# A change to a kernel

A Trainium2 kernel in raw Bass. Each change is traced through the code before it is run; then its result is given, and at the end why.

## The inputs

From the reference program:

~~~python
D_MODEL = 2048
BATCH = 1
SEQ = 256
DEPTH = 1
MIX_WIDTH = D_MODEL
ATTN_WIDTH = MIX_WIDTH // 2
SSM_WIDTH = MIX_WIDTH - ATTN_WIDTH
ATTN_HEAD_DIM = 128
ATTN_HEADS = ATTN_WIDTH // ATTN_HEAD_DIM
MOBA_BLOCK = 256
MOBA_TOPK = 3
Q_CHUNK = 32
SSM_HEAD_DIM = 64
SSM_HEADS = SSM_WIDTH // SSM_HEAD_DIM
SSM_GROUPS = 2
SSM_HEADS_PER_GROUP = SSM_HEADS // SSM_GROUPS
SSM_STATE = 128
SSM_CONV = 4
SSD_CHUNK = 128
XBC_WIDTH = SSM_WIDTH + 2 * SSM_GROUPS * SSM_STATE
IN_COLS = 3 * ATTN_WIDTH + SSM_WIDTH + XBC_WIDTH + SSM_HEADS
SPLIT_POINTS = (ATTN_WIDTH, 2 * ATTN_WIDTH, 3 * ATTN_WIDTH,
                3 * ATTN_WIDTH + SSM_WIDTH, 3 * ATTN_WIDTH + SSM_WIDTH + XBC_WIDTH)
D_FF = 5632
FFN_CONV = 3
EPS = 1e-6
N_META = 16
CONV_W = D_MODEL // 2
N_CONV_GROUPS = 16
CONV_K = 3
RWKV_W = D_MODEL // 2
HEAD_N = 64
N_RWKV_HEADS = RWKV_W // HEAD_N
DECAY_LORA = 96
AAA_LORA = 96
GATE_LORA = 256
FFN_K = 3
RMS_EPS = 1e-6
GN_EPS = 64e-5
DECAY_SCALE = math.exp(-0.5)
def setup_inputs(seed=0):
    out = dict(first_inputs(seed))
    for name, value in second_inputs(seed + 1).items():
        if name != "x":
            out[name + "_2"] = value
    return out
def setup_inputs(seed=0):
    import zlib
    import numpy as np
    out = dict(_drawn_inputs(seed))
    spreads = {}
    factors = {'q_norm_w': 8.0,
     'k_norm_w': 8.0,
     'ssm_norm_w': 3.129,
     'norm2_w': 3.046,
     'ffn_conv_b': 3.011,
     'w_decay_up_2': 126.365,
     'a_up_2': 4.12,
     'a0_2': 3.118,
     'k_k_2': 200.0,
     'k_a_2': 8.184,
     'ln_x_w_2': 200.0,
     'ln_x_b_2': 200.0,
     'meta_tokens_2': 3.142,
     'g_pre_mix_2': 4.021,
     'r_k_2': 7.415,
     'g_post_mix_2': 7.663,
     'g_pre_ffn_2': 5.379,
     'g_post_ffn_2': 7.916,
     'w0_2': 8.0}
    for name, (base, spread) in spreads.items():
        noise = np.random.default_rng([zlib.crc32(name.encode()), seed]).standard_normal(out[name].shape)
        drawn = base * np.exp(spread * noise) if base else spread * noise
        out[name] = __import__('jax').numpy.asarray(drawn.astype(out[name].dtype))
    for name, factor in factors.items():
        out[name] = (out[name] * factor).astype(out[name].dtype)
    return out
~~~

## The kernel

This version passes the check below. Parts that the changes do not touch are left out, as marked.

~~~python
import math
from contextlib import ExitStack
import concourse.bass as bass
from concourse import mybir
ALU = mybir.AluOpType
ACT = mybir.ActivationFunctionType
F32 = mybir.dt.float32
F32R = mybir.dt.float32r
AX_X = mybir.AxisListType.X
P = 128
BIG = 1.0e30
class Semaphores:
# ... lines 13 to 18 left out
class Tally:
    def __init__(self, sem, names, start=0):
        self.sem, self.names, self.start = sem, names.split(), start
    def at(self, name, again=0):
        return self.sem, again * len(self.names) + (self.start + self.names.index(name) + 1)
# ... lines 24 to 37 left out
):
    _, SEQ, D = x.shape
# ... lines 40 to 50 left out
    CH = 128
    DFF = w_down.shape[1]
# ... lines 53 to 58 left out
    RB = 96
    RC = 32
# ... lines 61 to 74 left out
    S = Semaphores(nc)
# ... lines 76 to 82 left out
    RBT, RKT, STATE = ("rbt0", "rbt1"), ("rkt0", "rkt1"), ("state0_2", "state1_2")
# ... lines 84 to 92 left out
    def norm_at(name, what, n):
        before = int(name[1]) if what in ("sq", "add", "ss") else HI_NORMS.index(name)
# ... lines 95 to 111 left out
        at = sum(r[1] for r in rows)
# ... lines 113 to 190 left out
    both = ExitStack()
# ... lines 192 to 198 left out
    M.update(shared([
        *[(n, [4, RC], F32) for n in ("ldt", "lo", "rbt0", "rbt1", "akt", "rkt0", "rkt1", "ld", "l2", "l2t", "l4",
                                      "l4t", "l8", "p1", "p2", "p3", "p4", "lp", "pn", "tt")],
        ("rhs", [4, P], F32), ("trb", [12 * RC], F32),
        ("b_tok", [2 * P], F32), ("kv_tok", [2, 2 * P], F32), ("ru", [2, RB], F32),
        ("mt", [3, 2, 64], F32), ("state0_2", [2, 64], F32), ("state1_2", [2, 64], F32), ("t2", [2, RT], F32),
        ("ident32", [RC], F32), ("ident64", [64], F32),
        ("m_ldt", [RC], F32), ("m_lo", [RC], F32), ("m_r", [RC], F32), ("m_a", [RC], F32),
        ("m_ld", [RC], F32),
# ... lines 208 to 213 left out
    psum = nc.alloc_psum_tensor("psum", [P, 8, 512], F32)
# ... lines 215 to 221 left out
    f_rows = M["mixed"][:].rearrange("p k t -> p (k t)")[:, 0:2 * D] \
        .rearrange("p (b n) -> p b n", b=2)
    g_rows = M["squares2"][:].rearrange("p k t -> p (k t)")[:, 0:D]
    fg_last = M["ff"][:].rearrange("p k t -> p (k t)").rearrange("p (b n) -> p b n", b=2)
    sq_rows = M["conv"][:].rearrange("p k t -> p (k t)").rearrange("p (b n) -> p b n", b=4)
    def heads(kind, q):
        return Z[:, kind, 2 * q:2 * q + 2]
    def scratch(q):
        return M["low"][:, 0:2] if q else M["bonus"][:, 2:4]
    def over(ap, axis, n):
        wide = ap.unsqueeze(axis)
        shape = list(wide.shape)
        shape[axis] = n
        return wide.to_broadcast(shape)
    def four(bank, at):
        return psum[0:RB, bank, at:at + 4 * RC].rearrange("p (h t) -> p h t", t=RC)
    AT_LT, AT_L, AT_KA, AT_TB = 0, 128, 192, 128
    AT_RU, AT_MT, AT_ST, AT_Y = 0, 64, 192, 320
    STEP_BANK = 5
    def unit_rows(w):
        return w.rearrange("(j r p) n -> j p r n", r=RK, p=P)
    w_in1, w_out1, w_up1, w_dn1 = (unit_rows(w[0]) for w in (w_in, w_out, w_up, w_down))
    w_in2, w_out2, w_up2, w_dn2 = (unit_rows(w) for w in (w_in_2, w_out_2, w_gate_up_2, w_down_2))
    Q_G, K_G, V_G, Z_G, X_G, DT_G = 0, 4, 8, 12, 16, 22
    IN1_ORDER = [*range(X_G, X_G + 6), DT_G, *range(Q_G, Q_G + 4), *range(K_G, K_G + 4),
                 *range(Z_G, Z_G + 4), *range(V_G, V_G + 4)]
    IN1_UNITS = 4 * len(IN1_ORDER)
    FIRST_SLOT, END_SLOT = 12, IN1_UNITS + 16
    def in1_at(c):
        return IN1_ORDER.index(c)
    CV_FIRST = (12, 13, 17, 18, 22, 25)
    CV_TAPS = (13, 14, 18, 20, 23, 26)
    CV_SILU = [t + 3 for t in CV_TAPS]
    STEP = [42 + 3 * n for n in range(8)]
    QK = [44 + 6 * n for n in range(4)]
    SILU_Z = [65 + 4 * n for n in range(4)]
# ... lines 258 to 264 stand in the diff
    N_SLOT = PRE + STAGES
# ... lines 266 to 272 stand in the diff
            if k and at % 16 == 0:
                ends.append(n)
        assert at == 336 and len(ends) == len(LOOP_IN2)
        return table, ends
    def side_pair(n):
        return 2 if n in (0, 2) else 0
    LOOP_ROWS, GROUP_END = rows_by_slot()
    LAST_ROWS = GROUP_END[-1]
    GE = dict(zip(LOOP_IN2, GROUP_END))
    def quiet(n):
        while (n - PRE) % SLOTS != 4:
            n += 1
        return n
    def scan_begin(q):
        return PRE + 36 * (q // 2) + 6 * (q % 2)
    K_SQUARE, K_SUM, K_CLAMP, K_ROOT, R_BEGIN, BONUS, V_BEGIN = ({} for _ in range(7))
# ... lines 289 to 296 stand in the diff
            R_BEGIN[q_] = max(GE[f"r{q_}"] + 1, K_ROOT[q_] + 4)
            assert R_BEGIN[q_ - 1] + 1 < at_
        BONUS[q_] = R_BEGIN[q_] + 2
        V_BEGIN[q_] = max(GE[f"v{q_}"] + 1, R_BEGIN[q_] + 3)
        assert R_BEGIN[q_] + 1 < scan_begin(q_) and V_BEGIN[q_] + 1 < scan_begin(q_) + 5
    G_BEGIN, G_ROOT = {}, {}
    for q_ in range(3):
        G_BEGIN[q_] = max(scan_begin(q_) + 35, V_BEGIN[3] + 2 if q_ == 0 else G_ROOT[q_ - 1] + 4)
        G_ROOT[q_] = quiet(G_BEGIN[q_] + 4) if q_ < 2 else G_BEGIN[q_] + 4
    assert G_ROOT[1] + 3 <= G_BEGIN[2] and G_ROOT[2] + 1 < N_SLOT
    assert all(GE[f"h{q_}"] + 1 > scan_begin(q_) + 35 for q_ in range(2))
    def unit_end(n):
        return next(s for s, (a, b) in enumerate(LOOP_ROWS) if b >= 4 * n + 4)
    LAST_UNIT_0 = unit_end(4 * len(LOOP_IN2) - 4)
    BEFORE_LOOP = 7
    HI_SLOT = {n: unit_end(n - 4) + 1 for n in range(8, 4 * len(LOOP_IN2) + 4)}
    LO_SLOT = {n: unit_end(n - 4) + 2 for n in range(8, 4 * len(LOOP_IN2) + 4)}
    HI_SLOT[BEFORE_LOOP] = LO_SLOT[BEFORE_LOOP] = 0
    n_param_loads = {"first_params": 0, "params_landed": 0}
    with nc.Block() as block:
        @block.sync
        def _(sp):
            def load(u, slot, src, wide=256):
                if not isinstance(u, int) or u >= NSLOT:
                    sp.wait_ge(S["lo_done"], u - NSLOT + 1)
                dst = raw[:, slot].rearrange("p (r n) -> p r n", r=RK)[:, :, 0:wide]
                sp.dma_start(dst, src).then_inc(landed[slot], 16)
            def load_group(u, w, c0, wide=256):
                for j in range(4):
                    load(u + j, j, w[j][:, :, bass.ds(c0, wide)], wide)
            def half_loads(u, w, first_by_k=False, upper_first=False):
                for half in range(2):
                    by_k = first_by_k and half == 0
                    blocks = 2 * (1 - half if upper_first else half)
                    with sp.Fori(0, 4) as i:
                        for n in range(4):
# ... lines 333 to 344 left out
            def load_params(first_pack):
                for ap, count, at in rows:
                    done = 0
                    while done < count and ap is not None:
                        pack, row = divmod(at + done, P)
                        k = min(count - done, P - row)
                        if (pack == 0) == first_pack:
                            sem = "first_params" if first_pack else "params_landed"
                            sp.dma_start(M["packs"][row:row + k, pack], ap[done:done + k]) \
                                .then_inc(S[sem], 16)
                            n_param_loads[sem] += 1
                        done += k
            load_params(True)
            u = stream.unit0["in1"]
            for g in range(4):
                c0 = 256 * IN1_ORDER[0]
                load(u + g, g, w_in1[g][:, :, c0:c0 + 256])
# ... lines 362 to 383 left out
            def ffn_loads(name, w_up, w_dn, by_rows):
                u = stream.unit0[name]
                def ups(u, i):
                    for j, c0 in enumerate((0, 256, DFF, DFF + 256)):
                        load_group(u + 4 * j, w_up, c0 + 512 * i)
# ... lines 389 to 398 left out
                else:
                    for n in range(12):
                        k, j = divmod(n, 3)
                        c0 = (0, 256, DFF)[j]
                        load(u + n, n % 4, w_up[k][:, :, c0:c0 + 256])
# ... lines 404 to 415 left out
            for n, name in enumerate([*FIRST_IN2[2:], *LOOP_IN2]):
# ... lines 417 to 427 left out
        def _(pool):
# ... lines 429 to 438 left out
            h3 = halves[:].rearrange("p (b c) -> p b c", b=2)
            select(h3, h3, [[-64, 2], [0, 64]], ALU.is_ge, 0.0, 0, 1)
            select(h3, h3, [[64, 2], [0, 64]], ALU.is_ge, 0.0, 63, -1)
# ... lines 442 to 469 left out
            sk = M["scan_keep"][:].rearrange("p (c t) -> p c t", t=RC)
            pool.memset(M["scan_keep"][:], 1.0).then_inc(S["made"], 1)
            made[0] += 1
            select(sk, sk, [[0, RT // RC], [1, RC]], ALU.is_gt, 0.0, 0, 0)
            wide = M["t2"][0:RB].rearrange("p a t -> p (a t)")
            def wide_of(name):
                n = ("m_ldt", "m_lo", "m_r", "m_a", "m_ld").index(name)
                return wide[:, RB * n:RB * n + RB]
# ... lines 478 to 489 left out
            same("m_r", RC)
            beyond("m_r", ALU.is_ge, 1)
            same("m_a", RC)
# ... lines 493 to 495 left out
            same("m_lo", RC)
# ... lines 497 to 501 left out
            def fold(m, w):
                plus(m[0:RB], w[:, 0:RC], w[:, RC:2 * RC])
                plus(m[0:RB], m[0:RB], w[:, 2 * RC:RB])
            for n in ("m_ldt", "m_r", "m_a", "m_ld", "m_lo"):
                fold(M[n], wide_of(n))
            plus(M["m_lo"][0:RB, 0:RC], M["m_lo"][0:RB, 0:RC], M["m_ld"][0:RB, 0:RC], ALU.subtract)
            i32 = M["ident32"][0:RB]
            plus(i32, ident[0:RB, 0:RC], ident[0:RB, RC:2 * RC])
            plus(i32, i32, ident[0:RB, 2 * RC:RB])
# ... lines 511 to 538 left out
        def _(act):
# ... lines 540 to 588 left out
            now = [FIRST_SLOT]
            def until(slot):
                while now[0] < slot:
                    yield
# ... lines 593 to 679 left out
            def attention():
                for p in range(4):
                    for b in range(2):
                        yield from until(AT[p] + 2 + b)
                        act.wait_ge(S["at_shift"], 2 * p + b + 1)
                        for k, (lo, wide) in enumerate(((0, P), (P, 256))):
                            sc = M["scores"][:, b, lo:lo + wide]
# ... lines 687 to 710 left out
            for s in range(FIRST_SLOT, END_SLOT + 1):
                now[0] = s
# ... lines 713 to 716 left out
            for d in range(8):
# ... lines 718 to 722 left out
                elif d == 6:
# ... lines 724 to 853 left out
            def kk_root(q):
                act.wait_ge(S["kk_max"], q + 1)
# ... lines 856 to 859 left out
            uc = u + 20
# ... lines 861 to 870 left out
            hi(uc, 0)
            kk_root(0)
            hi(uc + 1, 1)
# ... lines 874 to 877 left out
            hi(uc + 2, 2)
            decay_exp(Z_K, Z_R, others, 1)
            hi(uc + 3, 3)
            decay_exp(Z_R, Z_R, others, -1)
            for n in range(4, BEFORE_LOOP):
                hi(uc + n, n % 4)
            now = [0]
            def until(slot):
                while now[0] < slot:
                    yield
# ... lines 888 to 896 left out
            def kk_roots():
                for q in range(1, 4):
                    yield from until(K_SQUARE[q])
                    kk_square(q)
                    yield from until(K_ROOT[q])
# ... lines 902 to 918 left out
            def serve():
                for n, s in HI_SLOT.items():
                    if s == now[0]:
                        hi(uc + n, n % 4)
                for steps in side:
                    next(steps, None)
                now[0] += 1
            def stage(x, i, st):
# ... lines 927 to 933 left out
                elif st == 2:
                    act.wait_ge(*dve_at("p2", i))
                    act.activation(M["l4"][0:RB], four(4, 0), ACT.Copy).then_inc(done_at, 1)
                elif st == 3:
# ... lines 938 to 942 left out
                elif st == 5:
# ... lines 944 to 947 left out
                elif st == 6:
# ... lines 949 to 952 left out
            for _ in range(PRE):
# ... lines 954 to 959 left out
            assert now[0] == N_SLOT
            for n, s in HI_SLOT.items():
                if s >= N_SLOT:
                    hi(uc + n, n % 4)
# ... lines 964 to 1059 left out
        def _(dve):
            def lo(u, slot):
                dve.wait_ge(S["hi_done"], u + 1)
                dve.tensor_tensor(w_lo[:, slot], raw[:, slot], w_hi[:, slot].bitcast(F32),
                                  ALU.subtract).then_inc(S["lo_done"], 1)
# ... lines 1065 to 1069 left out
            def leave(u_end, pair, dst, T, rows_=P, how="scaled", single=False, t0=0):
# ... lines 1071 to 1078 left out
                elif how == "added":
# ... lines 1080 to 1154 left out
            now = [FIRST_SLOT]
            def until(slot):
                while now[0] < slot:
                    yield
# ... lines 1159 to 1210 left out
            def products(n):
# ... lines 1212 to 1216 left out
                if c:
                    dve.wait_ge(S["sg_e1"], (n + 1) // 2)
                    e3 = M["cte"][:, 0].rearrange("p (h l) -> p h l", l=CH)
                    c3 = M["cte"][:, 1].rearrange("p (h l) -> p h l", l=CH)
                    dve.tensor_tensor(c3, e3, over(proj[:, 42 + hb // 2, cs], 1, 4), ALU.mult) \
# ... lines 1222 to 1361 left out
            def attention():
                dve.wait_ge(S["made"], MADE_CAUSAL)
                for p in range(4):
# ... lines 1365 to 1380 left out
                    for b in range(2):
# ... lines 1382 to 1386 left out
                        for k, (at, wide) in enumerate(((0, P), (P, 256))):
                            dve.tensor_scalar(sc[:, at:at + wide], sc[:, at:at + wide],
# ... lines 1389 to 1407 left out
            for s in range(FIRST_SLOT, END_SLOT + 1):
                now[0] = s
# ... lines 1410 to 1414 left out
            for d in range(8):
# ... lines 1416 to 1418 left out
                elif d in (5, 6):
# ... lines 1420 to 1422 left out
            def ffn(name, norm, lead, cc, vals, by_rows, ending):
# ... lines 1424 to 1520 left out
                for d in range(8):
# ... lines 1522 to 1524 left out
                    elif d == 4:
                        product(i)
                    elif d == 5:
# ... lines 1528 to 1579 left out
            for t, wide in ((kc, PAD), (kkt, PAD), (rc, PAD + SKIP)):
                dve.memset(t[:, :, 0:wide], 0.0).then_inc(S["pads"], 1)
            done = [0]
            def did(ins):
                done[0] += 1
                ins.then_inc(S["side_vector"], 1)
            def after_own():
                dve.wait_ge(S["side_vector"], done[0])
# ... lines 1588 to 1607 left out
            def kk_clamp(q):
# ... lines 1609 to 1611 left out
                dve.tensor_scalar(tmp, psum[:, b:b + 2, 0:RT], 1e-24, None, ALU.max) \
                    .then_inc(S["kk_max"], 1)
# ... lines 1614 to 1639 left out
            def r_finish(q):
# ... lines 1641 to 1650 left out
                if q < 2:
                    t = slice(2, RW) if q else slice(0, 2)
                    dve.wait_ge(S["decay_exp"], 3 * q + 3)
                    link(dve.tensor_copy(M["wc"][:, t], Z[:, Z_R, t].rearrange(
                        "p a (c t) -> p a c t", t=RC)[:, :, :, RC - 1]))
                dve.tensor_tensor(heads(Z_R, q), heads(Z_R, q), rc[:], ALU.mult) \
                    .then_inc(S["q_ready"], 1)
            def v_shift(q):
                t, tmp = heads(Z_V, q), scratch(q)
                cur, prev = t[:, :, PAD:RT], t[:, :, PAD - 1:RT - 1]
                dve.wait_ge(S["bo_sum"], q + 1)
                did(dve.tensor_tensor(tmp[:, :, 0:T2], prev, cur, ALU.subtract))
                yield
                after_own()
                for j in range(2):
                    dve.scalar_tensor_tensor(
                        out=t[:, j, PAD:RT], in0=tmp[:, j, 0:T2], scalar=col(c_mu + 16 + 2 * q + j),
                        in1=t[:, j, PAD:RT], op0=ALU.mult, op1=ALU.add).then_inc(S["v_made"], 1)
                yield
                dve.wait_ge(S["v_made"], 2 * q + 2)
                dve.tensor_tensor(bonus[:, 2 * q:2 * q + 2, PAD:RT], psum[:, 2:4, 0:T2],
                                  t[:, :, PAD:RT], ALU.mult).then_inc(S["bonus_made"], 1)
# ... lines 1673 to 1733 left out
            def mask4(name):
                m = M[name][0:RB, 0:RC]
# ... lines 1736 to 1744 left out
            uc, gc = u + 20, g0 + 5
            gate_b, gate_c = M["gate_b"], M["gate_c"]
            now = [0]
            def leave_loop(n):
                kind, q = LOOP_IN2[n][0], int(LOOP_IN2[n][1])
                v = uc + 4 * n + 4
                if kind == "k":
                    leave(v, side_pair(n), kc[:, :, PAD:RT], T2)
                elif kind == "r":
                    leave(v, side_pair(n), rc[:, :, PAD + SKIP:RT], TS, t0=SKIP)
                elif kind == "v":
                    leave(v, side_pair(n), heads(Z_V, q)[:, :, PAD:RT], T2)
                elif kind == "b":
                    if q:
                        dve.wait_ge(S["cv_done"], q)
                    leave(v, side_pair(n), gate_b[:, :, TCS], TS, t0=SKIP)
                elif kind == "c":
                    leave(v, side_pair(n), gate_c[:, :, TCS], TS, t0=SKIP)
                else:
                    dve.wait_ge(S["unit_used"], v)
                    dve.wait_ge(S["cv_step"], 7 * q + 1)
                    dve.tensor_tensor(gate_c[:, :, TCS], bank_pair(side_pair(n), TS), gate_c[:, :, TCS],
                                      ALU.mult) \
                        .then_inc(S["evicted"], 1)
            def conv_taps(q):
                y = y_conv(2 * q, 2)
                for k in range(3):
                    for p in range(2):
                        c, yp = col(c_conv2 + 8 * (2 - k) + 2 * q + p), y[:, p]
                        if k == 0:
                            dve.tensor_scalar(yp[:, TCS], gate_c[:, p, TCS], c, None, ALU.mult) \
                                .then_inc(S["cv_step"], 1)
                            continue
                        dve.wait_ge(S["cv_step"], 7 * q + 2 * k + p)
                        late = yp[:, SKIP + k:T2]
                        dve.scalar_tensor_tensor(out=late, in0=gate_c[:, p, SKIP:T2 - k], scalar=c,
                                                 in1=late, op0=ALU.mult, op1=ALU.add) \
                            .then_inc(S["cv_step"], 1)
                    yield
                dve.wait_ge(S["cv_step"], 7 * q + 7)
                dve.tensor_tensor(y[:, :, TCS], y[:, :, TCS], gate_b[:, :, TCS], ALU.mult) \
                    .then_inc(S["cv_done"], 1)
            def until(slot):
# ... lines 1788 to 1799 stand in the diff
                    yield from k_finish(q)
                    yield from until(R_BEGIN[q])
                    dve.wait_ge(S["evicted"], gc + LOOP_IN2.index(f"r{q}") + 1)
                    yield from r_finish(q)
                    yield from until(V_BEGIN[q])
                    dve.wait_ge(S["evicted"], gc + LOOP_IN2.index(f"v{q}") + 1)
                    yield from v_shift(q)
            def convs():
                for q in range(4):
                    yield from until(GE[f"c{q}"] + 1)
                    dve.wait_ge(S["evicted"], gc + LOOP_IN2.index(f"c{q}") + 1)
                    dve.tensor_tensor(gate_c[:, :, TCS], gate_c[:, :, TCS], over(rstd[:, TCS], 1, 2),
                                      ALU.mult).then_inc(S["cv_step"], 1)
                    yield from until(GE[f"h{q}"] + 1)
                    dve.wait_ge(S["evicted"], gc + LOOP_IN2.index(f"h{q}") + 1)
                    yield from conv_taps(q)
            def y_of(q):
                return heads(Z_A, q)[:, :, PAD:RT]
            def gn_centre(q):
                b = 2 if q < 3 else 4
                dve.wait_ge(S["gn_mean"], q + 1)
                dve.scalar_tensor_tensor(out=y_of(q), in0=psum[:, b:b + 2, 0:T2], scalar=-1.0 / 64,
                                         in1=y_of(q), op0=ALU.mult, op1=ALU.add) \
                    .then_inc(S["gn_centred"], 1)
            def gn_variance(q):
                b = 2 if q < 3 else 4
                dve.wait_ge(S["gn_ss"], q + 1)
                dve.tensor_scalar(M["t2"][:], psum[:, b:b + 2, 0:RT], 1.0 / 64, GN_EPS, ALU.mult,
                                  ALU.add).then_inc(S["gn_used"], 1)
            def gn_scale(q):
                dve.wait_ge(S["gn_root"], 2 * q + 2)
                link(dve.tensor_tensor(heads(Z_A, q), heads(Z_A, q), M["t2"][:], ALU.mult))
                yield
                for j in (2 * q, 2 * q + 1):
                    y = Z[:, Z_A, j]
                    link(dve.tensor_scalar(y, y, col(c_lnw + j), col(c_lnb + j), ALU.mult, ALU.add))
                yield
                dve.wait_ge(S["bonus_made"], q + 1)
                link(dve.tensor_tensor(y_of(q), y_of(q), bonus[:, 2 * q:2 * q + 2, PAD:RT], ALU.add))
            def gn_gate(q):
                b = 2 if q < 2 else 6
                dve.wait_ge(S["gate_made"], q + 1)
                dve.tensor_tensor(y_of(q), y_of(q), psum[:, b:b + 2, 0:T2], ALU.mult) \
                    .then_inc(S["gn_done"], 1)
            def group_norms():
                for q in range(3):
                    yield from until(G_BEGIN[q] + 1)
                    gn_centre(q)
                    yield from until(G_BEGIN[q] + 3)
                    gn_variance(q)
                    yield from until(G_ROOT[q] + 1)
                    yield from gn_scale(q)
                    yield
                    if q < 2:
                        gn_gate(q)
            def conv_lo(n, tiles):
                dve.wait_ge(S["mix_hi"], 4 + n)
                y = y_conv(tiles.start, tiles.stop - tiles.start)
                dve.tensor_tensor(act_lo[:, tiles, TC3], y[:, :, TC3],
                                  act_hi[:, tiles, TC3].bitcast(F32), ALU.subtract) \
                    .then_inc(S["mix_lo"], 1)
            def first_conv_lo():
                yield from until(LAST_UNIT_0 + 2)
# ... lines 1863 to 1876 stand in the diff
                pe_at, own_at, done_at = rw_pe[x].at, rw_dve[x].at, S[f"rw_vector_{x}"]
                state = M[STATE[x]]
                steps = psum[:, STEP_BANK:STEP_BANK + 3]
                if st == 0:
                    if tt == 0:
                        if i:
                            dve.wait_ge(S[f"rw_end_{x}"], i)
                        dve.memset(state[:], 0.0).then_inc(S[f"rw_s_{x}"], 1)
                    dve.wait_ge(*pe_at("scores", i))
                    masked(x, "ldt", 5, AT_LT, "m_ldt", 0)
                    masked(x, "ld", 5, AT_L, "m_ld")
                    masked(x, "lo", 5, AT_L, "m_lo")
                    masked(x, RBT[x], 5, AT_LT, "m_r", 1)
                    masked(x, "akt", 5, AT_KA, "m_a", 0)
                    masked(x, RKT[x], 5, AT_KA, "m_r", 1)
                    dve.wait_ge(*own_at("ldt", i))
                    dve.tensor_tensor(M["p1"][0:RB], M["ldt"][0:RB], over(M["ident32"][0:RB], 1, 4),
                                      ALU.add).then_inc(done_at, 1)
                elif st == 1:
                    dve.wait_ge(*pe_at("l2t", i))
                    dve.tensor_copy(M["l2"][0:RB], four(4, 0)).then_inc(done_at, 1)
                elif st == 2:
                    dve.wait_ge(*pe_at("p2m", i))
                    dve.tensor_copy(M["l4t"][0:RB], four(4, P)).then_inc(done_at, 1)
                    dve.tensor_tensor(M["p2"][0:RB], four(4, 2 * P), M["p1"][0:RB], ALU.add) \
                        .then_inc(done_at, 1)
                elif st == 3:
                    dve.wait_ge(*pe_at("ta", i))
                    dve.wait_ge(*own_at("p2", i))
                    dve.tensor_tensor(M["p3"][0:RB], four(4, P), M["p2"][0:RB], ALU.add) \
                        .then_inc(done_at, 1)
                elif st == 4:
                    dve.wait_ge(*pe_at("tk", i))
                    dve.wait_ge(*own_at("p3", i))
                    dve.tensor_tensor(M["p4"][0:RB], four(4, 0), M["p3"][0:RB], ALU.add) \
                        .then_inc(done_at, 1)
                    dve.tensor_copy(M["kv_tok"][0:RB, 0], psum[0:RB, 4, P:P + 256]) \
                        .then_inc(done_at, 1)
                elif st == 5:
                    dve.wait_ge(*pe_at("tv", i))
                    dve.tensor_copy(M["lp"][0:RB], four(4, 0)).then_inc(done_at, 1)
                elif st == 6:
# ... lines 1919 to 1922 left out
                elif st == 7:
# ... lines 1924 to 1926 left out
                elif st == 8:
                    dve.wait_ge(*pe_at("um", i))
                    dve.tensor_tensor(
                        ru[:].rearrange("k p (c t) -> k p c t", t=RC),
                        steps[:, :, AT_RU:AT_RU + 64].rearrange("k c (p t) -> k p c t", p=2),
                        heads(Z_R, q)[:, :, RB * tt:RB * tt + RB].rearrange(
                            "k p (c t) -> k p c t", t=RC), ALU.add).then_inc(done_at, 1)
                    dve.tensor_tensor(
                        mt[:], steps[:, :, AT_MT:AT_MT + 128].rearrange("k c (p j) -> k c p j", p=2),
                        over(over(M["ident64"][:], 1, 2), 1, 3), ALU.add).then_inc(done_at, 1)
                else:
# ... lines 1938 to 1940 left out
                    dve.tensor_tensor(
                        state[:],
                        steps[:, c, AT_ST:AT_ST + 128].rearrange("k (p j) -> k p j", p=2),
                        w.to_broadcast([P, 2, 64]), ALU.mult).then_inc(S[f"rw_s_{x}"], 1)
                    if c == 2:
                        dve.tensor_copy(
                            heads(Z_A, q)[:, :, RB * tt:RB * tt + RB].rearrange(
                                "k p (c t) -> k p c t", t=RC),
                            steps[:, :, AT_Y:AT_Y + 64].rearrange("k c (p t) -> k p c t", p=2)) \
                            .then_inc(S[f"rw_end_{x}"], 1)
            for _ in range(PRE):
# ... lines 1952 to 1957 left out
            assert now[0] == N_SLOT
            for steps in side:
                at_once(steps)
            for n, s in LO_SLOT.items():
                if s >= N_SLOT:
                    lo(uc + n, n % 4)
# ... lines 1964 to 2067 left out
        def _(pe):
# ... lines 2069 to 2169 left out
            now = [FIRST_SLOT]
            def until(slot):
                while now[0] < slot:
                    yield
# ... lines 2174 to 2197 left out
            def head_products(n):
# ... lines 2199 to 2202 left out
                elif hb >= 2:
# ... lines 2204 to 2335 left out
            for s in range(FIRST_SLOT, END_SLOT):
                now[0] = s
# ... lines 2338 to 2344 left out
            def ffn(name, norm, T, tc, by_rows):
# ... lines 2346 to 2353 left out
                def downs(v, g, i, hi_, lo_):
                    pe.wait_ge(S["ff_fflo"], i + (n0 + 1))
                    if by_rows:
                        for d in range(8):
# ... lines 2358 to 2360 left out
                            elif k == 0:
# ... lines 2362 to 2441 left out
            def bonus_sums(q):
                pe.wait_ge(S["bo_scaled"], 2 * q + 2)
                if q:
                    pe.wait_ge(S["kk_max"], q + 1)
# ... lines 2446 to 2463 left out
            b_tok, kv, ru = M["b_tok"], M["kv_tok"], M["ru"]
            halfp = [slice(64 * e, 64 * e + 64) for e in range(2)]
            chunk = [slice(RC * c, RC * c + RC) for c in range(3)]
            def each_tile(done, lhs, rhs_, bank, at, wide=RC):
                for h in range(4):
                    for s in chunk:
                        mm = pe.matmul(psum[s, bank, at + wide * h:at + wide * h + wide],
                                       lhs[s, h], rhs_(s, h), start=True, stop=True)
                mm.then_inc(done, 1)
            def tile_of(name):
                return lambda s, h: M[name][s, h]
            uc, gc = u + 20, g0 + 5
            now = [0]
            def gn_mean(q):
                b = 2 if q < 3 else 4
                if q == 0:
                    pe.wait_ge(S["bonus_made"], 4)
                elif q < 3:
                    pe.wait_ge(S["gn_done"], q)
                pe.wait_ge(S[f"rw_end_{q % 2}"], 3 * (q // 2) + 3)
                for j in range(2):
                    mm = pe.matmul(psum[:, b + j, 0:T2], halves[:], heads(Z_A, q)[:, j, PAD:RT],
                                   start=True, stop=True)
                mm.then_inc(S["gn_mean"], 1)
            def gn_squares(q):
                b = 2 if q < 3 else 4
                pe.wait_ge(S["gn_sq"], q + 1)
                for j in range(2):
                    mm = pe.matmul(psum[:, b + j, 0:RT], halves[:], M["t2"][:, j], start=True,
                                   stop=True)
                mm.then_inc(S["gn_ss"], 1)
            def gn_gate(q):
                b = 2 if q < 2 else 6
                if q < 2:
                    pe.wait_ge(S["gn_used"], q + 1)
                elif q == 2:
                    pe.wait_ge(S["rw_end_1"], 6)
                else:
                    pe.wait_ge(S["gn_done"], 3)
                for j in range(2):
                    at = P * (2 * q + j)
                    for k in range(2):
                        mm = pe.matmul(psum[:, b + j, 0:T2], M["w_low"][:, k, at:at + P],
                                       low[:, 2 + k, PAD:RT], start=(k == 0), stop=(k == 1))
                mm.then_inc(S["gate_made"], 1)
            def until(slot):
# ... lines 2510 to 2516 stand in the diff
                    kk_sums(q)
                    yield from until(BONUS[q])
                    bonus_sums(q)
                pe.wait_ge(S["low_landed"], 48)
                for q in range(3):
                    yield from until(G_BEGIN[q] + 1)
                    gn_mean(q)
                    yield from until(G_BEGIN[q] + 3)
                    gn_squares(q)
                    if q < 2:
                        yield from until(G_ROOT[q] + 1)
                        gn_gate(q)
            side = side_pe()
            def fill():
                next(side, None)
                for k in range(*LOOP_ROWS[now[0]]):
                    n, j, r = k // 16, k % 16 // RK, k % RK
# ... lines 2534 to 2539 stand in the diff
                        pe.wait_ge(S["lo_done"], uc + 4 * n + j + 1)
                    tc, T = (TC2, T2) if LOOP_IN2[n][0] in "kv" else (TCS, TS)
                    mm = unit_row(j, side_pair(n), act_hi[:, :, tc], act_lo[:, :, tc], 4 * j, T,
                                  j == 0, j == 3, r)
                    if r == RK - 1:
                        mm.then_inc(S["unit_used"], 1)
                now[0] += 1
            def turned(done, q, tt, kind, bank, at):
                for p in range(2):
                    mm = pe.transpose(psum[0:RB, bank, at + P * p:at + P * p + P],
                                      Z[:, kind, 2 * q + p, RB * tt:RB * tt + RB], ident[:])
                mm.then_inc(done, 1)
            def by_head(lhs, rhs, at, wide, start=False, stop=False):
                for p in range(2):
                    for c in range(3):
                        for e in range(2):
                            o = psum[halfp[e], STEP_BANK + c, at + wide * p:at + wide * p + wide]
                            mm = pe.matmul(o, lhs(chunk[c], 2 * p + e), rhs(chunk[c], 2 * p + e),
                                           start=start and p == 0, stop=stop,
                                           skip_group_check=True)
                return mm
            def tok(t, k):
                return lambda s, h: t[s, k, 64 * h:64 * h + 64]
            def rhs_part(k):
                return lambda s, h: M["rhs"][s, h, 64 * k:64 * k + 64]
            def t_rbt(s, h):
                return M["trb"][s, RC * h:RC * h + RC]
            def t_b(s, h):
                return M["trb"][s, AT_TB + 64 * h:AT_TB + 64 * h + 64]
            def early(x, i, st, j):
                q, tt = 2 * (i // 3) + x, i % 3
                dve_at, act_at, done = rw_dve[x].at, rw_act[x].at, S[f"rw_tensor_{x}"]
                together = 0 <= j < 6
                if st == 0:
                    if i:
                        pe.wait_ge(S[f"rw_end_{x}"], i)
                    elif x == 0:
                        pe.wait_ge(S["evicted"], gc + 3)
                    if tt == 0:
                        pe.wait_ge(S["q_ready"], 3 * q + 3)
                    def z_at(kind, e, p, c, n=1):
                        t = RB * tt + RC * c
                        z = Z[halfp[e], kind:kind + n, 2 * q + p, t:t + RC]
                        return z if n > 1 else z[:, 0]
                    def scores(lhs, rhs, n, at):
                        for p in range(2):
                            for c in range(3):
                                for e in range(2):
                                    o = at + RC * n * p
                                    mm = pe.matmul(psum[chunk[c], 5 + e, o:o + RC * n],
                                                   z_at(lhs, e, p, c), z_at(rhs, e, p, c, n),
                                                   start=True, stop=True)
                        return mm
                    assert Z_R == Z_A + 1
                    scores(Z_B, Z_A, 2, AT_LT)
                    scores(Z_A, Z_B, 1, AT_L)
                    scores(Z_K, Z_A, 2, AT_KA).then_inc(done, 1)
                elif st == 1:
# ... lines 2598 to 2601 left out
                    each_tile(done, M["ldt"], tile_of("ld"), 4, 0)
                    each_tile(done, M["ld"], tile_of("ldt"), 4, P)
                    turned(done, q, tt, Z_B, 7, 0)
                elif st == 2:
                    pe.wait_ge(*act_at("l2t_out", i))
                    pe.wait_ge(*dve_at("l2_out", i))
                    each_tile(done, M["l2t"], tile_of("l2"), 4, 0)
                    each_tile(done, M["l2"], tile_of("l2t"), 4, P)
                    each_tile(done, M["l2"], tile_of("p1"), 4, 2 * P)
                elif st == 3:
                    pe.wait_ge(*act_at("l4_out", i))
                    pe.wait_ge(*dve_at("p2", i))
                    each_tile(done, M["l4t"], tile_of("l4"), 4, 0)
                    each_tile(done, M["l4"], tile_of("p2"), 4, P)
                    turned(done, q, tt, Z_A, 4, 256)
                elif st == 4:
                    pe.wait_ge(*act_at("rhs_a", i))
                    pe.wait_ge(*dve_at("p3", i))
                    each_tile(done, M["l8"], tile_of("p3"), 4, 0)
                    turned(done, q, tt, Z_K, 4, P)
                else:
                    pe.wait_ge(*dve_at("kv_k", i))
                    if tt == 0:
                        pe.wait_ge(S["v_made"], 2 * q + 2)
                    each_tile(done, M["lo"], tile_of("p4"), 4, 0)
                    each_tile(done, M["p4"], lambda s, h: M["ident32"][s], 4, P)
                    turned(done, q, tt, Z_V, 4, 256)
            def late(x, i, st, j):
                q, tt = 2 * (i // 3) + x, i % 3
                dve_at, act_at, done = rw_dve[x].at, rw_act[x].at, S[f"rw_tensor_{x}"]
                together = 0 <= j < 6
                if st == 6:
                    pe.wait_ge(*dve_at("lp", i))
                    pe.wait_ge(*act_at("kv_v", i))
                    each_tile(done, M["lp"], tile_of("pn"), 4, 0)
                    each_tile(done, M["akt"], lambda s, h: kv[s, 1, 64 * h:64 * h + 64], 4, P, 64)
                elif st == 7:
                    pe.wait_ge(*dve_at("t", i))
                    if together:
                        pe.wait_ge(*rw_dve[1 - x].at("rkt", j))
                    each_tile(done, M["tt"], tile_of(RBT[x]), 5, 0)
                    each_tile(done, M["tt"], lambda s, h: b_tok[s, 64 * h:64 * h + 64], 5, AT_TB, 64)
                elif st == 8:
                    pe.wait_ge(*dve_at("trb", i))
                    pe.wait_ge(*act_at("rhs_v", i))
# ... lines 2647 to 2661 stand in the diff
                            at = AT_Y + RC * p
                            pe.matmul(psum[halfp[e], STEP_BANK + c, at:at + RC], state[halfp[e], p],
                                      ru[halfp[e], p, RC * c:RC * c + RC], start=False, stop=True,
                                      skip_group_check=True)
                    for p in range(2):
                        for e in range(2):
                            at = AT_ST + 64 * p
                            mm = pe.matmul(psum[halfp[e], STEP_BANK + c, at:at + 64],
                                           mt[halfp[e], c, p], state[halfp[e], p], start=False,
                                           stop=True, skip_group_check=True)
                    mm.then_inc(done, 1)
            for _ in range(PRE):
                fill()
            for g in range(STAGES):
                x = g // 6 % 2
                i, st = divmod(g - 6 * x, 12)
                j, st_late = divmod(g - 6 * (1 - x), 12)
                if 0 <= j < 6:
                    late(1 - x, j, st_late, i)
                if 0 <= i < 6:
                    early(x, i, st, j)
                fill()
            assert now[0] == N_SLOT
            u, g0 = stream.unit0["out2"], stream.group0["out2"]
            pe.wait_ge(S["evicted"], g0)
            pe.wait_ge(S["gn_used"], 3)
            pe.wait_ge(S["mix_lo"], 4)
            for i in range(4):
                for j in range(2):
                    for b in range(2):
                        if j == 0:
                            bank_free(g0 + 2 * i + b)
                        unit(u + 4 * i + 2 * j + b, 2 * j + b, (g0 + b) % 2, act_hi[:, :, TC3],
                             act_lo[:, :, TC3], 4 * j, T3, j == 0, j == 1)
                    if i == 0 and j == 0:
                        gn_gate(2)
                        gn_mean(3)
                        pe.wait_ge(S["mix_lo"], 5)
                if i == 0:
                    gn_gate(3)
                    gn_squares(3)
            pe.wait_ge(S["mix_lo"], 7)
            with pe.Fori(0, 3) as i:
                out_units(u + 4 * i + 16, g0 + 2 * i + 8, TC3, T3, 1, g0 % 2)
            half_group(u + 28, g0 + 14, 0, TC3, T3, 1, g0 % 2)
            bank_free(g0 + 15)
            for c in range(2):
                for j in range(2):
                    pe.wait_ge(S["lo_done"], u + 31 + j)
# ... lines 2711 to 2756 left out
~~~

## The check

Each version is built for the chip and then run in the instruction-level simulator with its race detector on. The run must end, and the outputs must be finite and agree with the reference within bounds. A version can fail by a data race, a semaphore race, a deadlock, NaN or inf, wrong values, a read of memory that it has not written, or a refusal by the build. The simulator fills memory that was never written with NaN and refuses most reads of bytes that still belong to an earlier tile. The race detector takes semaphore waits and drains, with what follows from them, as order. Queue order serves between TensorE's matmuls and transposes, except in the row-tile case below; on another engine it does not order a compute instruction's write after an earlier compute instruction's read, whatever the distance. It also counts as data races, when nothing orders them, two engines on one PSUM bank and 32-partition quadrant, reads included; two matmuls from different row tiles of one tiling mode into one bank and quadrant; and two Pool instructions in which different Q7 cores both read or both write the same 16 partitions, the cores being counted from each operand's start partition. A wait on an engine's compute instruction covers its earlier compute instructions. Most reads of SBUF or PSUM bytes last written under another tensor's name are refused, padding included.

## Change 1, to the kernel above

~~~diff
--- before.py
+++ after.py
@@ -258,7 +258,7 @@
     YN = (72, 80)
     AT = [78 + 6 * n for n in range(4)]
     FIRST_IN2 = ("low", "g", "k0", "r0", "v0")
-    LOOP_IN2 = "k1 r1 v1 k2 r2 v2 b0 k3 r3 v3 c0 h0 b1 c1 h1 b2 c2 h2 b3 c3 h3".split()
+    LOOP_IN2 = "k1 r1 v1 b0 k2 r2 v2 c0 k3 r3 v3 h0 b1 c1 h1 b2 c2 h2 b3 c3 h3".split()
     IN2_COLUMN = dict(b=0, c=1024, h=2048, r=3072, k=4096, v=5120)
     PRE, SLOTS = 9, 6
     STAGES = 78
@@ -266,7 +266,7 @@
     def rows_by_slot():
         table, ends, at, want = [], [], 0, 0
         for n in range(N_SLOT):
-            want += (5, 5, 6)[n % 3] if n < PRE else (4, 4, 4, 4, 3, 4)[(n - PRE) % SLOTS]
+            want = 16 * (n + 1) // 3 if n < PRE else 48 + min(-(-288 * (n - PRE + 1) // 77), 288)
             k = min(min(want, 336) - at, 16 - at % 16)
             table.append((at, at + k))
             at += k
@@ -289,8 +289,8 @@
     for q_ in range(1, 4):
         at_ = GE[f"k{q_}"]
         if q_ == 1:
-            K_SQUARE[1], K_SUM[1], K_CLAMP[1], K_ROOT[1] = at_ + 1, at_ + 2, at_ + 2, at_ + 3
-            R_BEGIN[1] = max(GE["r1"] + 1, K_ROOT[1] + 3)
+            K_SQUARE[1], K_SUM[1], K_CLAMP[1], K_ROOT[1] = at_ + 1, at_ + 3, at_ + 3, at_ + 4
+            R_BEGIN[1] = max(GE["r1"] + 1, K_ROOT[1] + 4)
         else:
             K_SQUARE[q_], K_SUM[q_], K_CLAMP[q_], K_ROOT[q_] = \
                 at_ + 3, at_ + 4, at_ + 5, quiet(at_ + 6)
@@ -1788,12 +1788,12 @@
                 while now[0] < slot:
                     yield
             def scan_inputs():
-                yield from until(2)
-                yield from v_shift(0)
                 for q in range(1, 4):
                     yield from until(GE[f"k{q}"] + 1)
                     dve.wait_ge(S["evicted"], gc + LOOP_IN2.index(f"k{q}") + 1)
                     yield from k_to_kk(q)
+                    if q == 1:
+                        yield from v_shift(0)
                     yield from until(K_CLAMP[q])
                     kk_clamp(q)
                     yield from until(K_ROOT[q] + 1)
@@ -1863,14 +1863,14 @@
                 conv_lo(0, slice(0, 4))
             side = [scan_inputs(), convs(), group_norms(), first_conv_lo()]
             def serve():
-                if now[0] in GROUP_END:
-                    leave_loop(GROUP_END.index(now[0]))
+                for n, s in LO_SLOT.items():
+                    if s == now[0]:
+                        lo(uc + n, n % 4)
                 for steps in side:
                     for _ in range(3 if now[0] < PRE else 2):
                         next(steps, None)
-                for n, s in LO_SLOT.items():
-                    if s == now[0]:
-                        lo(uc + n, n % 4)
+                if now[0] in GROUP_END:
+                    leave_loop(GROUP_END.index(now[0]))
                 now[0] += 1
             def stage(x, i, st):
                 q, tt = 2 * (i // 3) + x, i % 3
@@ -2510,7 +2510,7 @@
                 while now[0] < slot:
                     yield
             def side_pe():
-                yield from until(2)
+                yield from until(3)
                 bonus_sums(0)
                 for q in range(1, 4):
                     yield from until(K_SUM[q])
@@ -2534,6 +2534,8 @@
                     if j == 0 and r == 0:
                         if n == 0:
                             pe.wait_ge(S["kk_max"], 1)
+                        elif n == 2:
+                            pe.wait_ge(S["kk_max"], 2)
                         else:
                             pe.wait_ge(S["evicted"], gc + (n if n > 3 else n - 1))
                     if r == 0:
@@ -2647,15 +2649,16 @@
                     if together:
                         pe.wait_ge(*rw_act[1 - x].at("b_tok", j))
                     by_head(rhs_part(0), t_rbt, AT_RU, RC, True, True)
-                    by_head(rhs_part(0), t_b, AT_MT, 64, False, True)
-                    by_head(rhs_part(1), t_rbt, AT_Y, RC)
-                    by_head(tok(kv, 1), tile_of(RKT[x]), AT_Y, RC)
-                    by_head(t_b, rhs_part(1), AT_ST, 64)
-                    by_head(tok(kv, 0), tok(kv, 1), AT_ST, 64).then_inc(done, 1)
+                    by_head(rhs_part(0), t_b, AT_MT, 64, False, True).then_inc(done, 1)
                 else:
                     c, state = st - 9, M[STATE[x]]
                     if c == 0:
                         pe.wait_ge(*dve_at("mt", i))
+                        by_head(t_b, rhs_part(1), AT_ST, 64)
+                        by_head(tok(kv, 0), tok(kv, 1), AT_ST, 64)
+                    elif c == 1:
+                        by_head(rhs_part(1), t_rbt, AT_Y, RC)
+                        by_head(tok(kv, 1), tile_of(RKT[x]), AT_Y, RC)
                     pe.wait_ge(S[f"rw_s_{x}"], 10 * (i // 3) + 1 + 3 * tt + c)
                     for p in range(2):
                         for e in range(2):
~~~

### Trace

1. The hunks in order.
 - `LOOP_IN2` is reordered: b0 goes from index 6 to 3, c0 from 10 to 7, and the k2/r2/v2 and k3/r3/v3 groups shift. `GE` follows.
 - `want` becomes an absolute ramp, 16 rows per three slots in PRE and then 288 rows over 77 slots.
 - For q=1, `K_SUM`, `K_CLAMP`, `K_ROOT` and `R_BEGIN` move one later.
 - `v_shift(0)` moves from the head of `scan_inputs` to after `k_to_kk(1)`.
 - Vector `serve` now issues lo splits, then side steps, then `leave_loop`.
 - `bonus_sums(0)` moves from slot 2 to slot 3.
 - In `fill`, group n=2 waits `kk_max` 2 instead of `evicted` gc+1.
 - In `late`, stage 8 keeps only RU and MT. The ST products move to stage 9 (c==0) and the Y products to stage 10 (c==1), in banks 5, 6 and 7.

2. Table and assertions. PRE gives 5, 10, 16, 21, 26, 32, 37, 42, 48, so groups 0 to 2 end at slots 2, 5 and 8. Afterwards a group ends at slot 8+i, with i the first value where ceil(288i/77) reaches 16g. That gives 13, 17, 21, 25, 30, 34, 38, 42, 47, 51, 55, 60, 64, 68, 72, 77, 81, 85. These are 21 ends, `at` reaches 336, and N_SLOT is 87.
 - q=1: square 3, sum 5, clamp 5, root 6, R_BEGIN 10, V_BEGIN 13, against scan_begin 15.
 - q=2: k2 ends at 17, root is quiet(23)=25, R_BEGIN 29, V_BEGIN 32, scan_begin 45; `R_BEGIN[1]+1` = 11 < 17.
 - q=3: k3 ends at 34, root 43, R_BEGIN 47, V_BEGIN 50, scan_begin 51; 48 < 51 and 51 < 56.
 - G_BEGIN is 52, 65, 80 and G_ROOT is 61, 73, 84; 76 <= 80 and 85 < 87. h0 and h1 give 48 > 44 and 61 > 50.
 All the printed assertions hold.

3. Can a lo split come too late for its row? Unit 8 has unit_end(4)=3, so hi is at slot 4 and lo at 5; its rows 32 to 35 run in slot 6. Unit 9 has lo at slot 6, and row 36 runs in slot 6. The vector queue issues that lo before anything in the slot that needs the tensor queue's rows. In the loop, 13 rows separate unit_end(n-4) from the first use of unit n, at 3.74 per slot, so the first use is at least three slots on and the lo at least one slot ahead. No cycle appears.

4. Does group 2 still find its bank pair free? k1 and v1 share pair 2. `kk_max` 2 is posted by `kk_clamp(1)`, which follows `dve.wait_ge(S["evicted"], gc + LOOP_IN2.index(f"k{q}") + 1)`, so k1's eviction is covered. The clamp is due at slot 5, and its sum is issued at tensor slot 5, ahead of the slot-6 wait. The vector queue needs nothing from tensor slot 6 until slot 8, so this does not deadlock. `v_shift(0)` still stands before `kk_clamp(1)`, so `pe.wait_ge(S["kk_max"], q + 1)` in `bonus_sums(1)` covers its read of banks 2 and 3. Its scratch, `bonus[:, 2:4]`, is next written by `v_shift(1)` at slot 13 or later. The body of `k_to_kk` is left out.

5. Gates. b1 ends at 51 and waits `cv_done` 1. `conv_taps(0)` starts at 48 and finishes at 49, ahead of that wait in the same queue. c1 follows b1, so gate_c's overwrite is covered too. h0's eviction waits `cv_step` 1, posted at slot 31. The memory behind gate_b at the earlier slot 13 is in unprinted lines.

6. Are the operands of the moved products still intact? The other scan's early stages 3 and 4 accompany late stages 9 and 10. `kv_tok[0]` is rewritten after `pe_at("tk", i)`, which is issued after late stage 10, while the ST reads of it are in stage 9. `kv_tok[1]` is rewritten a stage later, in early stage 5. `rhs` part 1 and `trb` belong to the other scan's late stages, and `RKT[x]` is per scan. These survive.

7. Accumulation. RU with start=True at p==0 clears the bits in banks 5 to 7. For chunk 0, Y now receives the state product at stage 9 (overwriting, bit clear) and the moved products at stage 10 (adding). Chunks 1 and 2 receive them the other way round. The sum is the same, and Y is read only at c == 2. No wrong value comes from the flags.

8. Are the moved writes ordered against the vector reads of the same banks? ST at stage 9 stands behind `pe.wait_ge(*dve_at("mt", i))`, the last read of RU/MT, so it is safe. Stage 9 then issues the c=0 state products and increments `done`. The vector queue's stage 9 reads `steps[:, c, AT_ST:AT_ST + 128]` with c=0, which is bank 5 on all 128 partitions, and posts `rw_s`.

9. Stage 10, c=1. The first tensor instructions are now `by_head(rhs_part(1), t_rbt, AT_Y, RC)` and `by_head(tok(kv, 1), tile_of(RKT[x]), AT_Y, RC)`. Each loops `for c in range(3)` inside `by_head`, so it writes banks 5, 6 and 7, both halves. The line `pe.wait_ge(S[f"rw_s_{x}"], 10 * (i // 3) + 1 + 3 * tt + c)` comes after them. With i=0, x=0 it asks for 2, exactly the post of the c=0 state update that reads bank 5. So the wait covering that read stands behind the writes.

10. Does another wait cover it? Take x=0, i=0: stage 9 is g=9 (slot 18) and stage 10 is slot 19. Between them the tensor queue runs early stage 3 of the other scan, which waits `l4_out` and `p2`, both posted by stage 2 at slot 17. Then comes fill 18. Its lo splits were issued at slot 17 or earlier (step 3). Its group wait, for r2 after k2's end at 17, rests on a leave of slot 17. No side wait falls there: K_SUM[2] is 21 and BONUS[1] was 12. At slot 19 `late` goes before `early` and `fill`. Nothing orders the Y writes after the slot-18 vector read of bank 5.

11. The columns differ (AT_ST 192 to 319 against AT_Y 320 to 383), but the Trainium skill's PSUM page says a tensor write and a vector read in one bank and quadrant collide whatever the addresses. The check counts that as a race. The pattern recurs with every tile of both scans.

12. Weighing: steps 2 to 7 found no fault on the printed lines. The unordered pair of steps 8 to 10 depends on no unseen body and is met at the first tile. It raises no build refusal and no hang. The forecast is a data race in PSUM bank 5 between the c==1 Y products and the vector state update of c=0.

Verdict before the run: it fails with a data race (chance of passing: 6 in 100).

### Result

The version failed with a data race.

~~~text
PsumBankConflict: PSUM bank conflict (core 0): PE WRITE(psum) and the earlier DVE READ(psum) both use PSUM bank 5, partitions 0-31, and nothing orders them: the earlier instruction is DVE instruction #1182 and engine PE is only synchronized with DVE instructions through #1181.
Prior Instruction I-5315 : DVE TensorTensor wait:S[rw_tensor_0]>=21 out=[dt.float32@state0_2_set:[[128, 128], [1, 128]]] in=[dt.float32@psum_set+2752:[[4096, 128], [1, 128]], dt.float32@wc_set:[[72, 128], [9, 2], [0, 64]]] op=AluOpType.mult  update:S[rw_s_0]++1
Current Instruction I-12718 :  PE Matmult out=[dt.float32@psum_set+2880:[[4096, 64], [1, 32]]] in=[dt.float32@trb_set:[[384, 32], [1, 32]], dt.float32@rhs_set+64:[[512, 32], [1, 64]]] start_tensor_calc=False stop_tensor_calc=False tile_size=(32, 64) tile_position=(0, 0) 
~~~

## Trying a fix

Steps 8 to 10 found it: the tensor write at `psum_set+2880` is column 320 (`AT_Y`) of bank 5, issued at `c == 1` before its `rw_s` wait, while Vector #1182 reads column 192 (`AT_ST`). A repair can place that wait before the Y products.

~~~diff
--- before.py
+++ after.py
@@ -2653,4 +2653,5 @@
                 else:
                     c, state = st - 9, M[STATE[x]]
+                    pe.wait_ge(S[f"rw_s_{x}"], 10 * (i // 3) + 1 + 3 * tt + c)
                     if c == 0:
                         pe.wait_ge(*dve_at("mt", i))
@@ -2660,5 +2661,4 @@
                         by_head(rhs_part(1), t_rbt, AT_Y, RC)
                         by_head(tok(kv, 1), tile_of(RKT[x]), AT_Y, RC)
-                    pe.wait_ge(S[f"rw_s_{x}"], 10 * (i // 3) + 1 + 3 * tt + c)
                     for p in range(2):
                         for e in range(2):
~~~

At `c == 1` the wait asks for the post of the `c == 0` state update, so its bank 5 read is ordered before both Y products. The tensor queue already needed that same count in this stage, and at `c == 0` it needs only the earlier state, so no cycle is added. The remaining risk is a second fault from the reordered groups, above all the earlier eviction into `gate_b`, whose memory is not printed. Chance of passing: 70 in 100.

The patched version passed the check.

The run confirms that the order held with the wait ahead of the Y products, and that no second fault shows in the simulator; the patched version was not run on a chip. The patch cures the fault. The products for banks 6 and 7 now also wait for the `c == 0` update, which reads bank 5 alone. Placing both Y calls beside the ST calls at `c == 0`, behind the `mt` wait, would be another place; it was not run.

## Why change 1 failed

The rule that decides is that a tensor access and a vector access to one PSUM bank and quadrant need an order, whatever the columns. It is in the message and in the Trainium skill's PSUM page. In the passing kernel the Y products stood in stage 8, before the `done` on which the state reads rest.

That page also says overlapping accesses raise `PSUM_COLLISION` and corrupt reads, so a chip is exposed when they overlap; not run.

The trace in hindsight. Steps 8 to 10 decided it, and they hold: step 9 saw the `rw_s` wait behind writes to banks 5, 6 and 7, and step 10 looked for any other cover and found none. One statement in step 1 is false: for q=1 `K_SUM`, `K_CLAMP` and `K_ROOT` move one later, but `R_BEGIN` moves two, from slot 8 to 10, because its distance from `K_ROOT` also grows from 3 to 4. Step 2 uses the right value, 10, so the verdict does not rest on the slip. The gate_b memory question in step 5 and the body of `k_to_kk` in step 4 rested on left-out lines; the patched version keeps those parts of the change and passed, so the check found no fault in them. Recurrence at every tile (step 11) was not run.

To carry over. When accumulating matmuls move to a later stage, list every PSUM bank the helper's own loop touches, and check that the wait for the other engine's last read of each bank stands before the call, disjoint columns notwithstanding.
